# A change to a kernel

A Trainium2 kernel in raw Bass. Each change is traced through the code before it is run; then its result is given, and at the end why.

## The inputs

From the reference program:

~~~python
D_MODEL = 1024
BATCH = 1
SEQ = 1024
DEPTH = 1
ROPE_THETA = 500000.0
NORM_EPS = 1e-6
NEG_INF = -1e30
BLK = 128
A_HEADS = 8
HEAD_DIM = 64
A_ROT_DIM = HEAD_DIM // 4
DIL_PATTERNS = ((128, 1), (512, 4), (2048, 16))
A_WIDTH = A_HEADS * HEAD_DIM
B_HEADS = 8
MLA_Q_RANK = 256
MLA_KV_RANK = 128
MLA_NOPE = 64
MLA_ROPE = 32
MLA_V = 64
B_WIDTH = B_HEADS * MLA_V
MIX_WIDTH = A_WIDTH + B_WIDTH
IN_SPLITS = (A_WIDTH, A_WIDTH, A_WIDTH, MLA_Q_RANK, MLA_KV_RANK, MLA_ROPE)
IN_WIDTH = sum(IN_SPLITS)
PEER_HEADS = 8
PEER_NKEYS = 128
PEER_EXPERTS = PEER_NKEYS * PEER_NKEYS
PEER_QDIM = 256
PEER_TOPK = 16
PEER_CHUNK = 128
kernel_name = "hybrid_dilated_mla_peer_layer"
_drawn_inputs = setup_inputs
def setup_inputs(seed: int = 0) -> dict:
    key = jax.random.key(seed)
    ks = jax.random.split(key, 17)
    nrm = lambda k, shape, scale: jax.random.normal(k, shape, jnp.float32) * scale
    gain = lambda k, shape: 1.0 + 0.02 * jax.random.normal(k, shape, jnp.float32)
    x = jax.random.normal(ks[0], (BATCH, SEQ, D_MODEL), jnp.float32)
    offset = jax.random.randint(ks[1], (BATCH, 1), 0, 1024, dtype=jnp.int32)
    positions = (jnp.arange(SEQ, dtype=jnp.int32)[None, :] + offset).astype(jnp.int32)
    return {
        "x": x,
        "positions": positions,
        "g_mix": gain(ks[2], (DEPTH, D_MODEL)),
        "w_in": nrm(ks[3], (DEPTH, D_MODEL, IN_WIDTH), D_MODEL ** -0.5),
        "g_cq": gain(ks[4], (DEPTH, MLA_Q_RANK)),
        "w_uq": nrm(ks[5], (DEPTH, MLA_Q_RANK, B_HEADS * (MLA_NOPE + MLA_ROPE)), MLA_Q_RANK ** -0.5),
        "g_ckv": gain(ks[6], (DEPTH, MLA_KV_RANK)),
        "w_ukv": nrm(ks[7], (DEPTH, MLA_KV_RANK, B_HEADS * (MLA_NOPE + MLA_V)), MLA_KV_RANK ** -0.5),
        "w_out": nrm(ks[8], (DEPTH, MIX_WIDTH, D_MODEL), MIX_WIDTH ** -0.5),
        "g_ffn": gain(ks[9], (DEPTH, D_MODEL)),
        "w_pq": nrm(ks[10], (DEPTH, D_MODEL, PEER_HEADS * PEER_QDIM), D_MODEL ** -0.5),
        "sub_keys": nrm(ks[11], (DEPTH, PEER_HEADS, 2, PEER_NKEYS, PEER_QDIM // 2), (PEER_QDIM // 2) ** -0.5),
        "u_emb": nrm(ks[12], (DEPTH, PEER_EXPERTS, D_MODEL), D_MODEL ** -0.5),
        "v_emb": nrm(ks[13], (DEPTH, PEER_EXPERTS, D_MODEL), PEER_HEADS ** -0.5),
        "g_final": gain(ks[14], (D_MODEL,)),
    }
def setup_inputs(seed=0):
    import zlib
    import numpy as np
    out = dict(_drawn_inputs(seed))
    spreads = {}
    factors = {'g_mix': 4.135, 'g_cq': 7.603, 'g_ckv': 4.954, 'g_final': 8.261, 'g_ffn': 8.0}
    for name, (base, spread) in spreads.items():
        noise = np.random.default_rng([zlib.crc32(name.encode()), seed]).standard_normal(out[name].shape)
        drawn = base * np.exp(spread * noise) if base else spread * noise
        out[name] = __import__('jax').numpy.asarray(drawn.astype(out[name].dtype))
    for name, factor in factors.items():
        out[name] = (out[name] * factor).astype(out[name].dtype)
    return out
~~~

## The kernel

This version passes the check below. Parts that the changes do not touch are left out, as marked.

~~~python
from contextlib import ExitStack
import concourse.bass as bass
from concourse import mybir
P = 128
SEQ = 1024
D = 1024
NT = SEQ // P
KD = D // P
BANK = 512
HA, EA, ROT_A = 8, 64, 16
HM, NOPE, ROPE, VM = 8, 64, 32, 64
EM = NOPE + ROPE
QR, KR = 256, 128
WA = HA * EA
IN_W = 3 * WA + QR + KR + ROPE
UQ_W = HM * EM
UKV_W = HM * (NOPE + VM)
C_AT = 3 * WA
KV_AT = C_AT + QR
KR_AT = KV_AT + KR
MQ, MK, MV = 0, HM * EM, 2 * HM * EM
SM_W = 2 * HM * EM + HM * VM
NF = ROPE // 2
EPS = 1e-6
PH, NKEY, PQ, TOPK = 8, 128, 256, 16
HALFQ = PQ // 2
RUN = [TOPK // (a + 1) for a in range(TOPK)]
RUN_AT = [sum(RUN[:a]) for a in range(TOPK)]
# ... lines 29 to 34 stand in the diff
FT = T0 // P
NDT = NT - FT
HALF_AT = T0 % P
CH = 2
PRE = 16
PRE_STEP, PRE_AT = 8, 3
ACT_BANKS = (TD + BANK - 1) // BANK
ACT_COLS = TD // ACT_BANKS
TWO_PI_HI = 6.28125
TWO_PI_LO = 1.9353071795864769e-3
ROUND = 12582912.0
BIG = 1e30
ONE = 1
LOWEST = -3.0e38
f32 = mybir.dt.float32
f32r = mybir.dt.float32r
bf16 = mybir.dt.bfloat16
i32 = mybir.dt.int32
u32 = mybir.dt.uint32
ALU = mybir.AluOpType
ACT = mybir.ActivationFunctionType
AX = mybir.AxisListType.X
class Own:
    def __init__(self, eng, sem):
        self.eng, self.sem, self.n = eng, sem, 0
    def mark(self, ins):
        ins.then_inc(self.sem, 1)
        self.n += 1
        return self.n
    def link(self, ins):
        self.mark(ins)
        self.eng.wait_ge(self.sem, self.n)
    def sync(self):
        self.eng.wait_ge(self.sem, self.n)
    def restart(self):
        if self.n:
            self.eng.wait_ge(self.sem, self.n)
            self.eng.sem_clear(self.sem)
        self.n = 0
def open_counts(nc, sems):
    with nc.Block() as block:
        @block.sync
        def _(sp):
# ... lines 78 to 109 left out
def project_in(core, heads_a, heads_m, mask, mask_in):
    nc, ps, res = core.nc, core.ps, core.res
    I = core.i
    with ExitStack() as ctx:
# ... lines 114 to 123 left out
        turn = sb("turn", [P, NT, NF])
# ... lines 125 to 161 left out
        def _(sp):
            def load_x(n):
                sp.dma_start(res[:, 2 * n:2 * n + 2, :], x_v[:, 2 * n:2 * n + 2, :]).then_inc(x_in[n], 16)
            def first_heads(dst, src, i, at, dim, sent):
                for t, a, w in zip(dst, at, (dim, dim, EA)):
# ... lines 167 to 265 left out
        def _(dve):
            own = Own(dve, core.dve_own)
            dve.sem_inc(chunk_out, SLOTS)
            def row_norms(n):
                dve.wait_ge(ss_ready, ONE + n + 1)
                own.link(nc.vector.tensor_scalar(ss[:, :], ss[:, :], 1.0 / D, EPS, ALU.mult, ALU.add))
# ... lines 272 to 296 left out
            for s, quarter in ((0, 0.25), (1, 0.0)):
                r = trig[:, s, :, :]
                own.link(nc.vector.tensor_scalar(turn[:, :, :], ang[:, :, :], 0.15915494309189535, quarter,
                                                 ALU.mult, ALU.add))
                own.link(nc.vector.tensor_scalar_add(turn[:, :, :], turn[:, :, :], ROUND))
                own.link(nc.vector.tensor_scalar_add(turn[:, :, :], turn[:, :, :], -ROUND))
                own.link(nc.vector.scalar_tensor_tensor(out=r, in0=turn[:, :, :], scalar=-TWO_PI_HI,
                                                        in1=ang[:, :, :], op0=ALU.mult, op1=ALU.add))
                own.link(nc.vector.scalar_tensor_tensor(out=r, in0=turn[:, :, :], scalar=-TWO_PI_LO,
                                                        in1=r, op0=ALU.mult, op1=ALU.add))
                own.link(nc.vector.tensor_scalar(r, r, 2 * 3.14159265358979 * quarter, 3.1415925,
                                                 ALU.add, ALU.min))
# ... lines 309 to 312 left out
            def rotate(k, i, x1, x2, heads, step, o1=None, o2=None, copies=1):
# ... lines 314 to 325 left out
                own.mark(nc.vector.tensor_tensor(x2 if o2 is None else o2, t[2], t[3], ALU.add))
                own.sync()
            def mean_squares(n, k):
                dve.wait_ge(css_ready, ONE + n * 2 + k + 1)
                own.mark(nc.vector.tensor_scalar(ssc[:, k, 0:1], ssc[:, k, 0:1], 1.0 / QR, EPS, ALU.mult, ALU.add))
                own.mark(nc.vector.tensor_scalar(ssc[:, k, 1:2], ssc[:, k, 1:2], 1.0 / KR, EPS, ALU.mult, ALU.add))
# ... lines 332 to 438 left out
def attend(core, mixT, mask, nat_a, nat_m, w_out, w_out_in):
    nc, ps = core.nc, core.ps
    PAIRS_A, PAIRS = HA // 2, (HA + HM) // 2
    STEPS = PAIRS * NT
    UNITS = 2 * STEPS
    OUT_BANK = 6
    with ExitStack() as ctx:
        sb, new_sem = core.scope(ctx)
        made = []
        def sem(name):
            made.append(new_sem(name))
# ... lines 450 to 479 left out
        def v_loads(p):
            return sum(v_place(x) == v_place(p) and x not in (0, PAIRS_A) for x in range(p + 1))
# ... lines 482 to 486 left out
        def pieces_before(p):
            return sum(len(pieces(x)) for x in range(p))
        def head_steps(p):
            first = (3, 4, 5, 6) if in_a(p) else (0, 0, 1, 2, 3, 4, 5, 6)
            return [(p - 1) * NT + i for i in first]
# ... lines 492 to 494 left out
        def pieces_by(s):
            return len(pieces(0)) + sum(len(due(x)) for x in range(s + 1))
# ... lines 497 to 499 left out
        def fills_before(s):
            return sum(len(fills(x)) for x in range(s))
# ... lines 502 to 507 left out
        def _(sp):
            tiles_a = core.scr_a.rearrange("(i p) n -> p i n", p=P)
            tiles_m = core.scr_m.rearrange("(i p) n -> p i n", p=P)
            def load_qk(p):
                need(sp, head_turned, pieces_before(p))
                q, k, _ = natural(p)
                at = p if in_a(p) else p - PAIRS_A
                w = 2 * dim(p)
                tiles, q_at, k_at = (tiles_a, 0, WA) if in_a(p) else (tiles_m, MQ, MK)
                for dst, c in ((q, q_at + at * w), (k, k_at + at * w)):
# ... lines 518 to 536 left out
        def _(pe):
# ... lines 538 to 570 left out
            def turn(s, k, f):
# ... lines 572 to 601 left out
            for s in range(STEPS):
                if s + 1 < STEPS:
                    scores(s + 1)
                for f in range(len(fills(s))):
                    turn(s, 0, f)
                    turn(s, 1, f)
# ... lines 608 to 656 left out
        def _(dve):
            def masked(s, k):
# ... lines 659 to 662 left out
                nc.vector.tensor_tensor_reduce(
                    out=sm[:, k, 0:nk], in0=ps[:, 2 * k:2 * k + 2, :].rearrange("p b n -> p (b n)")[:, 0:nk],
                    in1=mask[:, int(not in_a(p)), (NT - 1 - i) * P:], scale=1.0, scalar=3.0e38, op0=ALU.add, op1=ALU.min,
# ... lines 666 to 690 left out
def project_out(core, mix, w_out, w_out_in, hn_hi, hn_lo, w_raw, keys, pq_in):
    nc, ps, res = core.nc, core.ps, core.res
    with ExitStack() as ctx:
# ... lines 694 to 739 left out
        def _(pe):
# ... lines 741 to 755 left out
            def pair(n, first, last):
                multiply(n, 0)
                if not first:
# ... lines 759 to 765 left out
        def _(act):
# ... lines 767 to 780 left out
            def pair(n, first, last):
                norms(n, 0)
                if not first:
# ... lines 784 to 790 left out
        def _(dve):
            own = Own(dve, core.dve_own)
            def add(n, k):
                dve.wait_ge(y_done, ONE + n * 2 + k + 1)
                h = row(res, n, k)
                nc.vector.tensor_tensor(h, split_banks(k).rearrange("p b n -> p (b n)"), h, ALU.add
                                        ).then_inc(h_ready, 1)
            def normalise(n, k):
                dve.wait_ge(hss_ready, ONE + n * 2 + k + 1)
                own.link(nc.vector.tensor_scalar(ss[:, k:k + 1], ss[:, k:k + 1], 1.0 / D, EPS, ALU.mult, ALU.add))
# ... lines 801 to 812 left out
            def low(n, k):
                dve.wait_ge(hi_ready, ONE + n * 2 + k + 1)
                at = slice((n * 2 + k) * P, (n * 2 + k + 1) * P)
                nc.vector.tensor_tensor(hn_lo[:, :, at], full[:, k, :, :], hn_hi[:, :, at].bitcast(f32), ALU.subtract
                                        ).then_inc(lo_ready, 1)
            def pair(n, first, last):
                add(n, 0)
                if not first:
                    copy_full(n - 1, 1)
                normalise(n, 0)
                if not first:
                    low(n - 1, 1)
                add(n, 1)
# ... lines 826 to 833 left out
def route(core, hn_hi, hn_lo, w_raw, keys, slotT, eid, eidT, sgate):
    nc, ps = core.nc, core.ps
    NS = PH * TOPK
# ... lines 837 to 840 left out
    NEAR_AT = [sum(NEAR[:a]) for a in range(HALF)]
    NN = sum(NEAR)
    with ExitStack() as ctx:
# ... lines 844 to 857 left out
        at = sb("at", [P, NT, TOPK], bf16)
# ... lines 859 to 871 left out
        slot = sb("slot", [P, 3, NDT, NS])
        eid_f = sb("eid_f", [P, GT, NS])
        eid0 = sb("eid0", [P, GT, NS], i32)
        gate0 = sb("gate0", [P, GT, NS])
# ... lines 876 to 878 left out
        parked, packed = sem("parked"), sem("packed")
# ... lines 880 to 896 left out
        def _(sp):
# ... lines 898 to 922 left out
            for dst, src in ((eid, eid0), (sgate, gate0)):
                for half in range(2):
                    for part in range(2):
                        sp.dma_start(dst[part * UNIT:(part + 1) * UNIT, :, half, :],
                                     src[half * UNIT:(half + 1) * UNIT, :, part * UNIT:(part + 1) * UNIT]
# ... lines 928 to 1013 left out
        def _(act):
# ... lines 1015 to 1104 left out
            for i in range(NDT):
                act.wait_ge(slotT_done, i + 1)
                skip = 0 if i else HALF_AT
                first = i * P - (HALF_AT if i else 0)
                nc.scalar.activation(slotT[:, :, first:first + P - skip],
                                     ps[:, i % 2, 0:3 * P].rearrange("p (z t) -> p z t", z=3)[:, :, skip:],
                                     ACT.Copy).then_inc(slotT_ready, 1)
        def pair_sums(eng, own, dst, src):
            for a in range(8):
                own.mark(eng.tensor_tensor(dst[:, :, RUN_AT[a]:RUN_AT[a] + RUN[a]],
                                           src[:, 0, :, a:a + 1].to_broadcast([P, NT, RUN[a]]),
                                           src[:, 1, :, 0:RUN[a]], ALU.add))
            own.mark(eng.tensor_tensor(dst[:, :, RUN_AT[8]:], src[:, 0, :, 8:16],
                                       src[:, 1, :, 0:1].to_broadcast([P, NT, 8]), ALU.add))
            own.sync()
        def near_sums(eng, own):
            for a in range(HALF):
                own.mark(eng.tensor_tensor(near[:, :, NEAR_AT[a]:NEAR_AT[a] + NEAR[a]],
                                           top_key[:, 0, :, a:a + 1].to_broadcast([P, NT, NEAR[a]]),
                                           top_key[:, 1, :, 0:NEAR[a]], ALU.add))
# ... lines 1125 to 1148 left out
        def _(dve):
# ... lines 1150 to 1177 left out
            def look(h, q):
                if not isinstance(h, int) or h * NQ + q >= 2:
                    dve.wait_ge(found_ready, ONE + h * NQ + q - 1)
                for z in range(2):
                    c = (NN, NC_)[z]
                    nc.vector.tensor_tensor(
                        hits[z][:, q % 2, :, :, :],
                        at[:, q * QT:(q + 1) * QT, z * HALF:(z + 1) * HALF].rearrange("p i (o k) -> p i o k", o=1)
# ... lines 1186 to 1188 left out
            def total(h, q):
                dve.wait_ge(found_ready, ONE + h * NQ + q + 1)
                near_f, far = (founds[z][:, :, :, :] for z in range(2))
                def fold(t, keep, at):
                    own.mark(nc.vector.tensor_tensor(t[:, :, 0:keep, :], t[:, :, 0:keep, :], t[:, :, at:at + keep, :],
                                                     ALU.add))
# ... lines 1195 to 1198 left out
                nc.vector.tensor_reduce(expert[:, q * QT:(q + 1) * QT, 0:HALF],
                                        near_f[:, :, 0:NN // 2, :].rearrange("p i c k -> p i k c"), AX, ALU.add
                                        ).then_inc(summed, 1)
                own.sync()
                nc.vector.tensor_reduce(expert[:, q * QT:(q + 1) * QT, HALF:],
                                        far[:, :, 0:13, :].rearrange("p i c k -> p i k c"), AX, ALU.add
                                        ).then_inc(summed, 1)
            def finish_gates(h):
                dve.wait_ge(ex_ready, ONE + h + 1)
                own.link(nc.vector.tensor_reduce(den[:, :], ex[:, :, :], AX, ALU.add))
# ... lines 1209 to 1214 left out
                total(h, 0)
            def finish_keys(h):
                total(h, 1)
# ... lines 1218 to 1226 left out
            def head(h, b, first=False, split_next=True):
                for z in range(2):
# ... lines 1229 to 1236 left out
                    if not first:
                        (finish_gates, finish_keys)[z](h - 1)
                if not first:
# ... lines 1240 to 1246 left out
                own.mark(nc.vector.tensor_copy(at[:, :, :], at_u[:, :, :]))
# ... lines 1248 to 1254 left out
            head(0, 0, first=True)
# ... lines 1256 to 1285 left out
def spread_gates(core, slotT, outer):
    nc, ps = core.nc, core.ps
    OCT = 8
    TU = BANK // NKEY
    NB = OCT // TU
    BUFS = 2
    PS_BUFS = 4
    EDGES = [0, *range(P - HALF_AT, TD + 1, P)]
# ... lines 1294 to 1296 left out
    with ExitStack() as ctx:
        sb, new_sem = core.scope(ctx)
        made = []
        def sem(name):
            made.append(new_sem(name))
# ... lines 1302 to 1307 left out
        first = sb("first", [P, BUFS, OCT, NKEY])
# ... lines 1309 to 1324 left out
        def _(sp):
# ... lines 1326 to 1330 left out
            assert NDT % 2 == 1
# ... lines 1332 to 1343 left out
        def _(dve):
# ... lines 1345 to 1349 left out
            for n in range(NOCT):
# ... lines 1351 to 1358 left out
                for t in range(OCT):
                    at = n * OCT + t
                    nc.vector.tensor_scalar(first[:, b, t, :], iota_f[:, :], flat[:, 0, at:at + 1], flat[:, 2, at:at + 1],
                                            ALU.is_equal, ALU.mult).then_inc(first_ready, 1)
                dve.wait_ge(ones_ready, n + 1)
                nc.vector.tensor_copy(second[:, b, ON_ACT:, :], one2[:, b, :, ON_ACT:].rearrange("p i t -> p t i")
                                      ).then_inc(second_dve, 1)
            for c in range(CH):
                lead.split_u(nc, dve, c)
        @block.tensor
        def _(pe):
            for n in range(NOCT):
                b, bank = n % BUFS, NB * (n % PS_BUFS)
                pe.wait_ge(first_ready, (n + 1) * OCT)
                pe.wait_ge(second_act, n + 1)
                pe.wait_ge(second_dve, n + 1)
                need(pe, gates_out, n - PS_BUFS + 1)
                for t in range(OCT):
                    slot = ps[:, bank + t // TU, :].rearrange("p (i t) -> p t i", t=TU)[:, t % TU, :]
                    last = nc.tensor.matmul(slot, first[:, b, t, :], second[:, b, t, :], start=True, stop=True)
                last.then_inc(spread_done, 1)
        @block.scalar
        def _(act):
            def widen(n):
                b = n % BUFS
                act.wait_ge(ones_ready, n + 1)
                need(act, spread_done, n - BUFS + 1)
                nc.scalar.activation(second[:, b, 0:ON_ACT, :], one2[:, b, :, 0:ON_ACT].rearrange("p i t -> p t i"),
                                     ACT.Copy).then_inc(second_act, 1)
            def copy_out(n):
                tile = max(k for k in range(NDT) if EDGES[k] <= n * OCT)
                at, bank = n * OCT - EDGES[tile], NB * (n % PS_BUFS)
                if at == 0:
                    need(act, sent[tile % 2], 16 * (tile // 2))
                act.wait_ge(spread_done, n + 1)
                nc.scalar.activation(
                    gates[tile % 2][:, :, at:at + OCT].rearrange("p j (u t) -> p j u t", u=NB),
                    ps[:, bank:bank + NB, :].rearrange("p u (j t) -> p j u t", t=TU), ACT.Copy).then_inc(gates_out, 1)
            widen(0)
            for n in range(NOCT):
                if n + 1 < NOCT:
                    widen(n + 1)
                else:
                    for c in range(CH):
                        lead.copy_u(nc, act, c)
                copy_out(n)
            act.wait_ge(gates_out, NOCT)
# ... lines 1406 to 1427 stand in the diff
    FILLS = KD
    ACTS, COLS = ACT_BANKS, ACT_COLS
    OUT_AT, OUT_PAIRS = 2, 2
    SUM_AT = 6
    NS = UNITS * UNIT
    STRIPS = 4
    ROWS = UNIT // STRIPS
    WIDE = P // STRIPS
# ... lines 1436 to 1446 stand in the diff
    assert len(late_units) <= 1
    in_loop = [x for x in range(UNITS) if x == 0 or CLOSE[x - 1] + 3 < NG]
    TILES = [(P - HALF_AT, 0), *((P, P - HALF_AT + i * P) for i in range(NDT - 1))]
    with ExitStack() as ctx:
        sb, new_sem = core.scope(ctx)
        made = []
        def sem(name):
            made.append(new_sem(name))
            return made[-1]
        late = lambda name, shape, dt=f32: ctx.enter_context(nc.sbuf_tensor(name, shape, dt, side="right"))
        hn_hi, hn_lo, u_raw, u_hi, u_lo, v_raw = (lead.hn_hi, lead.hn_lo, lead.u_raw, lead.u_hi, lead.u_lo,
                                                  lead.v_raw)
        hn_in, u_in, v_in, last_sent = lead.hn_in, lead.u_in, lead.v_in, lead.last_sent
        u_hi_ready, u_lo_ready = lead.u_hi_ready, lead.u_lo_ready
        w = sb("w", [P, CH, TD])
        v_hi, v_lo = sb("v_hi", [P, CH, D], f32r), sb("v_lo", [P, CH, D], f32r)
        w_hi, w_lo = sb("w_hi2", [P, 2, CH, TD], f32r), sb("w_lo2", [P, 2, CH, TD], f32r)
        acc = sb("acc", [P, KD, TD])
        norm_ss, norm_r = sb("norm_ss", [P, UNITS + NDT]), sb("norm_r", [P, UNITS + NDT])
        rows, tail, gain = late("rows", [P, 2, D]), late("tail", [P, D]), late("gain", [P, D])
        early = late("early", [P, TD])
        u_ring, v_ring = late("u_ring", [P, U_RING, D]), late("v_ring", [P, V_RING, D])
        junk = late("junk_e", [P, D], bf16)
        dots, coef, coefT = late("dots", [P, 2, UNIT]), late("coef", [P, 2, P]), late("coefT", [P, UNIT])
        strip = late("strip", [P, 2, STRIP])
        tail_in, tail_zero, early_in, gain_in, unit_sent, y_sent, rest_in = (sem(x) for x in (
            "tail_in", "tail_zero", "early_in", "gain_in", "unit_sent", "y_sent", "rest_in"))
        rows_in = [sem(f"rows_in{r}") for r in range(2)]
        ss_ready, ms_ready, rms_ready, y_ready = (sem(x) for x in ("ss_ready_f", "ms_ready_f", "rms_ready_f", "y_ready_f"))
        gate_in = [sem(f"gate_in{c}") for c in range(CH)]
        u_row_in = [sem(f"u_row_in{r}") for r in range(U_RING)]
        v_row_in = [sem(f"v_row_in{r}") for r in range(V_RING)]
        act_done, gelu_ready = sem("act_done"), sem("gelu_ready")
        w_ready, w_hi_ready, w_lo_ready, v_hi_ready, v_lo_ready = (sem(x) for x in (
            "w_ready", "w_hi_ready", "w_lo_ready", "v_hi_ready", "v_lo_ready"))
        out_done, added, dot_ready, row_gelu, coef_ready = (sem(x) for x in (
            "out_done", "added", "dot_ready", "row_gelu", "coef_ready"))
        coef_turned, coefT_ready, strip_zero, strip_ready, sums_done, sums_added = (sem(x) for x in (
            "coef_turned", "coefT_ready", "strip_zero", "strip_ready", "sums_done", "sums_added"))
        acc_turned, rest_added = sem("acc_turned"), sem("rest_added")
        clear_counts(nc, made)
        block = ctx.enter_context(nc.Block())
        v_v = core.i["v_rows"].rearrange("(i j) d -> j i d", j=NKEY)
# ... lines 1490 to 1494 left out
        def reals(n):
            return sum(place(m) is None for m in range(n))
        def before(n):
            n -= CH
            while n >= 0 and place(n) is not None:
                n -= CH
            return n
        def turns(g):
            return [x for x in range(UNITS) if g == TURN[x]]
# ... lines 1504 to 1508 left out
        def _(sp):
            out_v = core.out.rearrange("b (i p) d -> p (b i) d", p=P)
            def load_u(g, c):
                n = g * CH + c
                if g < NG and place(n) is None:
# ... lines 1514 to 1517 left out
            def load_gate(g, c):
                if g < NG:
# ... lines 1520 to 1522 left out
            def load_early(g, c):
                k = place(g * CH + c)
                if g < NG and k is not None:
                    need(sp, w_ready, (k - 1) * PRE_STEP + PRE_AT + 1 if k else 0)
                    sp.dma_start(early[:, :], core.scr_act[k]).then_inc(early_in, 16)
            def load_v(g, c):
                if g < NG:
# ... lines 1530 to 1532 left out
            def load_rows(x):
                if x < UNITS:
                    need(sp, dot_ready, (x - 1) * UNIT)
                    src = core.scr_rows[x % 2 * UNIT:(x % 2 + 1) * UNIT, x // 2, :]
                    for h in range(2):
                        sp.dma_start(rows[h * UNIT:(h + 1) * UNIT, x % 2, :], src).then_inc(rows_in[x % 2], 16)
            def load_tail(x):
                if x < UNITS:
                    sp.wait_ge(tail_zero, 1)
                    need(sp, unit_sent, 16 * STRIPS * x)
                    for k in range(STRIPS):
                        at = x % 2 * UNIT + k * ROWS
                        sp.dma_start(tail[k * WIDE:k * WIDE + ROWS, :], core.scr_h[at:at + ROWS, x // 2, :]
                                     ).then_inc(tail_in, 16)
            def store_unit(x):
                sp.wait_ge(y_ready, x + 1)
                for k in range(STRIPS):
                    at = x % 2 * UNIT + k * ROWS
                    sp.dma_start(out_v[at:at + ROWS, x // 2, :], tail[k * WIDE:k * WIDE + ROWS, :]
# ... lines 1552 to 1572 left out
            for g in range(NG):
# ... lines 1574 to 1581 left out
                for x in turns(g):
# ... lines 1583 to 1587 left out
            sp.wait_ge(dot_ready, NS)
            for x, (n, at) in enumerate(TILES):
# ... lines 1590 to 1599 left out
        def _(pool):
# ... lines 1601 to 1604 left out
            def gather_u(n):
                x, k = n // UNIT, n % UNIT
# ... lines 1607 to 1610 left out
            def gather_v(m):
                x, t = m // UNIT, m % UNIT % STRIPS * ROWS + m % UNIT // STRIPS
                need(pool, sums_done, (m - V_RING) // STRIPS + 1)
                col = x % 2 * UNIT + t
                pool.indirect_dma_start(v_ring[:, m % V_RING, :], None, core.i["v_rows"],
                                        bass.IndirectOffsetOnAxis(eidT[:, x // 2, col:col + 1], 0)
                                        ).then_inc(v_row_in[m % V_RING], 16)
            u = v = 0
            for g in range(1, NG):
                nu, nv = u_by[g] - u_by[g - 1], v_by[g] - v_by[g - 1]
                for e in range(nu + nv):
                    if (u - u_by[g - 1]) * (nu + nv) <= e * nu and u < u_by[g]:
                        gather_u(u)
                        u += 1
                    else:
                        gather_v(v)
                        v += 1
        @block.tensor
        def _(pe):
            def activations(g, c):
                n = g * CH + c
                if g >= NG or place(n) is not None:
                    return
                pe.wait_ge(u_hi_ready, reals(n) + 1)
                pe.wait_ge(u_lo_ready, reals(n) + 1)
                need(pe, w_ready, n)
                terms = [(x, y, j) for j in range(KD) for x, y in ((u_hi, hn_hi), (u_hi, hn_lo), (u_lo, hn_hi))]
                for a in range(ACTS):
                    for m, (x, y, j) in enumerate(terms):
                        last = nc.tensor.matmul(ps[:, a, 0:COLS], x[:, c, j, :], y[:, j, a * COLS:(a + 1) * COLS],
                                                start=m == 0, stop=m == len(terms) - 1)
                last.then_inc(act_done, 1)
            def out(g, fills):
                b = g % 2
                pe.wait_ge(w_hi_ready, (g + 1) * CH)
                pe.wait_ge(w_lo_ready, (g + 1) * CH)
                pe.wait_ge(v_hi_ready, (g + 1) * CH)
                pe.wait_ge(v_lo_ready, (g + 1) * CH)
                for f in fills:
                    F = g * FILLS + f
                    need(pe, added, F - OUT_PAIRS + 1)
                    terms = [(x, y, c) for c in range(CH) for x, y in ((v_hi, w_hi), (v_hi, w_lo), (v_lo, w_hi))]
                    for m, (x, y, c) in enumerate(terms):
                        for a in range(ACTS):
                            last = nc.tensor.matmul(ps[:, OUT_AT + F % OUT_PAIRS * 2 + a, 0:COLS],
                                                    x[:, c, f * P:(f + 1) * P], y[:, b, c, a * COLS:(a + 1) * COLS],
# ... lines 1657 to 1668 stand in the diff
                if i == 0:
                    need(pe, sums_added, x)
                if q % PIECE == 0:
                    pe.wait_ge(strip_ready, p + 1)
                for k in range(STRIPS):
                    n = q * STRIPS + k
                    pe.wait_ge(v_row_in[n % V_RING], 16 * (n // V_RING + 1))
                for half in range(2):
                    for k in range(STRIPS):
                        n = q * STRIPS + k
                        at = (k * PIECE + i % PIECE) * WIDE + WIDE - 1 - i
                        last = nc.tensor.matmul(ps[k * WIDE:(k + 1) * WIDE, SUM_AT + half, :],
                                                strip[:, p % 2, at:at + WIDE],
                                                v_ring[:, n % V_RING, half * BANK:(half + 1) * BANK],
                                                start=i == 0, stop=i == ROWS - 1)
                last.then_inc(sums_done, 1)
            nexts = [0]
            def catch_up(rows_by):
                while (nexts[0] + 1) * STRIPS <= rows_by:
                    sums(nexts[0])
                    nexts[0] += 1
            def turn_acc(x):
                n, at = TILES[x]
                if x == 0:
                    pe.wait_ge(added, NG * FILLS)
                need(pe, rest_added, x - 2)
                for j in range(KD):
                    last = nc.tensor.transpose(ps[0:n, x % 3 * 2 + j // 4, j % 4 * P:(j % 4 + 1) * P],
                                               acc[:, j, at:at + n], core.ident[:, :])
                last.then_inc(acc_turned, 1)
            pe.wait_ge(hn_in, 32)
# ... lines 1700 to 1713 stand in the diff
        def order(x, dense):
            return UNITS + x if dense else x
        @block.scalar
        def _(act):
            def copy_u(g, c):
                n = g * CH + c
                if g < NG and place(n) is None:
                    act.wait_ge(u_in[c], 16 * sum(place(m) is None for m in range(c, n + 1, CH)))
                    if before(n) >= 0:
                        act.wait_ge(act_done, reals(before(n)) + 1)
                    nc.scalar.activation(u_hi[:, c, :, :], u_raw[:, c, :].rearrange("p (j e) -> p j e", e=P),
                                         ACT.Copy).then_inc(u_hi_ready, 1)
            def gelu(g, c):
                if g < NG and place(g * CH + c) is None:
                    act.wait_ge(act_done, reals(g * CH + c) + 1)
                    nc.scalar.activation(ps[:, 0:ACTS, 0:COLS], ps[:, 0:ACTS, 0:COLS], ACT.Gelu).then_inc(gelu_ready, 1)
            def copy_w(g, c):
                if g < NG:
                    act.wait_ge(w_ready, g * CH + c + 1)
                    need(act, out_done, (g - 1) * FILLS)
                    nc.scalar.activation(w_hi[:, g % 2, c, :], w[:, c, :], ACT.Copy).then_inc(w_hi_ready, 1)
            def copy_v(g, c):
                act.wait_ge(v_in[c], 16 * (g + 1))
                need(act, out_done, g * FILLS)
                nc.scalar.activation(v_hi[:, c, :], v_raw[:, c, :], ACT.Copy).then_inc(v_hi_ready, 1)
            def unit_gelu(x):
                act.wait_ge(dot_ready, (x + 1) * UNIT)
                nc.scalar.activation(dots[:, x % 2, :], dots[:, x % 2, :], ACT.Gelu).then_inc(row_gelu, 1)
            def chunk(g, c):
                gelu(g, c)
                copy_u(g + 1, c)
                copy_w(g, c)
            def square(x, dense):
                o = order(x, dense)
                if dense:
                    act.wait_ge(rest_added, x + 1)
                else:
                    act.wait_ge(sums_added, x + 1)
                need(act, ss_ready, o)
                n = TILES[x][0] if dense else P
                src = rest(x)[0:n, :] if dense else tail[:, :]
                nc.scalar.activation(junk[0:n, :], src, ACT.Square, accum_out=norm_ss[0:n, o:o + 1]).then_inc(ss_ready, 1)
# ... lines 1756 to 1762 left out
            for g in range(NG):
                for x in turns(g):
# ... lines 1765 to 1780 left out
        def _(dve):
            own = Own(dve, core.dve_own)
            def split_u(g, c):
                if g < NG and place(g * CH + c) is None:
                    dve.wait_ge(u_hi_ready, reals(g * CH + c) + 1)
                    nc.vector.tensor_tensor(u_lo[:, c, :, :], u_raw[:, c, :].rearrange("p (j e) -> p j e", e=P),
                                            u_hi[:, c, :, :].bitcast(f32), ALU.subtract).then_inc(u_lo_ready, 1)
            def gated(g, c):
                if g < NG:
                    dve.wait_ge(gate_in[c], 16 * (g + 1))
                    if place(g * CH + c) is not None:
                        dve.wait_ge(early_in, 16 * (place(g * CH + c) + 1))
                        nc.vector.tensor_tensor(w[:, c, :], early[:, :], w[:, c, :], ALU.mult).then_inc(w_ready, 1)
                        return
                    dve.wait_ge(gelu_ready, reals(g * CH + c) + 1)
                    half = w[:, c, :].rearrange("p (a t) -> p a t", a=ACTS)
                    nc.vector.tensor_tensor(half, ps[:, 0:ACTS, 0:COLS], half, ALU.mult).then_inc(w_ready, 1)
            def split_w(g, c):
                if g < NG:
                    dve.wait_ge(w_hi_ready, g * CH + c + 1)
                    nc.vector.tensor_tensor(w_lo[:, g % 2, c, :], w[:, c, :], w_hi[:, g % 2, c, :].bitcast(f32),
                                            ALU.subtract).then_inc(w_lo_ready, 1)
            def split_v(g, c):
                dve.wait_ge(v_hi_ready, g * CH + c + 1)
                nc.vector.tensor_tensor(v_lo[:, c, :], v_raw[:, c, :], v_hi[:, c, :].bitcast(f32), ALU.subtract
                                        ).then_inc(v_lo_ready, 1)
            def add(g, f):
                if g < 0:
                    return
                F = g * FILLS + f
                dve.wait_ge(out_done, F + 1)
                at = OUT_AT + F % OUT_PAIRS * 2
                into = acc[:, f, :].rearrange("p (a t) -> p a t", a=ACTS)
                if g == 0:
                    nc.vector.tensor_copy(into, ps[:, at:at + 2, 0:COLS]).then_inc(added, 1)
                else:
                    need(dve, added, F - FILLS + 1)
                    nc.vector.tensor_tensor(into, ps[:, at:at + 2, 0:COLS], into, ALU.add).then_inc(added, 1)
            def dot(n):
                x, k = n // UNIT, n % UNIT
                if k == 0:
                    dve.wait_ge(rows_in[x % 2], 32 * (x // 2 + 1))
                dve.wait_ge(u_row_in[n % U_RING], 16 * (n // U_RING + 1))
                u = u_ring[:, n % U_RING, :]
                nc.vector.tensor_tensor_reduce(out=u, in0=u, in1=rows[:, x % 2, :], scale=1.0, scalar=0.0,
                                               op0=ALU.mult, op1=ALU.add, accum_out=dots[:, x % 2, k:k + 1]
                                               ).then_inc(dot_ready, 1)
# ... lines 1828 to 1834 stand in the diff
                need(dve, coef_turned, x - 1)
                twice = lambda t: t.rearrange("p (o k) -> p o k", o=1).to_broadcast([P, 2, UNIT])
# ... lines 1837 to 1843 stand in the diff
                    half = slice(h * UNIT, (h + 1) * UNIT)
                    own.mark(nc.vector.tensor_copy(coefT[half, :], ps[half, at, half]))
                own.sync()
                dve.sem_inc(coefT_ready, 1)
            def write_strip(g):
                for p in range(UNITS * PIECES):
                    if WROTE[p] == g:
                        b = p % PIECES
                        if p == 0:
                            dve.wait_ge(strip_zero, 1)
                        dve.wait_ge(coefT_ready, p // PIECES + 1)
                        need(dve, sums_done, (p - 1) * PIECE)
                        nc.vector.tensor_copy(
                            strip[:, p % 2, WIDE - 1:STRIP - 1:WIDE].rearrange("p (q r) -> p q r", q=STRIPS),
                            coefT[:, :].rearrange("p (q m) -> p q m", q=STRIPS)[:, :, b * PIECE:(b + 1) * PIECE]
                        ).then_inc(strip_ready, 1)
            def close(x):
                dve.wait_ge(sums_done, (x + 1) * ROWS)
                dve.wait_ge(tail_in, 16 * STRIPS * (x + 1))
                nc.vector.tensor_tensor(tail[:, :], ps[:, SUM_AT:SUM_AT + 2, :].rearrange("p b n -> p (b n)"),
                                        tail[:, :], ALU.add).then_inc(sums_added, 1)
            def add_rest(x):
                n = TILES[x][0]
                if x == 0:
                    dve.wait_ge(rest_in, 16 * NDT)
                dve.wait_ge(acc_turned, x + 1)
                at = x % 3 * 2
                nc.vector.tensor_tensor(rest(x)[0:n, :], ps[0:n, at:at + 2, :].rearrange("p b n -> p (b n)"),
                                        rest(x)[0:n, :], ALU.add).then_inc(rest_added, 1)
            def mean(x, dense):
                o = order(x, dense)
                n = TILES[x][0] if dense else P
                dve.wait_ge(ss_ready, o + 1)
                nc.vector.tensor_scalar(norm_ss[0:n, o:o + 1], norm_ss[0:n, o:o + 1], 1.0 / D, EPS, ALU.mult, ALU.add
                                        ).then_inc(ms_ready, 1)
            def scale(x, dense):
                o = order(x, dense)
                n = TILES[x][0] if dense else P
                y = rest(x)[0:n, :] if dense else tail[:, :]
                dve.wait_ge(rms_ready, o + 1)
                own.link(nc.vector.reciprocal(norm_r[0:n, o:o + 1], norm_r[0:n, o:o + 1]))
                nc.vector.scalar_tensor_tensor(out=y, in0=y, scalar=norm_r[0:n, o:o + 1], in1=gain[0:n, :],
                                               op0=ALU.mult, op1=ALU.mult).then_inc(y_ready, 1)
            gated(0, 0)
            split_u(1, 0)
            split_w(0, 0)
# ... lines 1890 to 1922 stand in the diff
                    scale(x, False)
            add(NG - 1, FILLS - 1)
            for x in late_units:
                close(x)
            for x in range(NDT):
                add_rest(x)
                if x:
                    mean(x - 1, True)
                    scale(x - 1, True)
                else:
                    for y in late_units:
                        mean(y, False)
                        scale(y, False)
            mean(NDT - 1, True)
            scale(NDT - 1, True)
def layer(nc, ins, out):
    with ExitStack() as ctx, ExitStack() as outer:
        core = Core(nc, ctx, ins, out)
        with ExitStack() as mid:
            sb, sem = core.scope(mid)
            core.res = sb("res", [P, NT, D])
            att = ExitStack()
            right = lambda name, shape: att.enter_context(nc.sbuf_tensor(name, shape, f32, side="right"))
            mask = right("mask", [P, 2, SEQ])
            heads = {"a": [right(f"{x}_a", [P, NT, 2 * EA]) for x in ("qn", "kn", "vn")],
                     "m": [right(f"{x}_m", [P, NT, 2 * w]) for x, w in (("qn", EM), ("kn", EM), ("vn", VM))]}
            mask_in, w_out_in = sem("mask_in"), sem("w_out_in")
            clear_counts(nc, (mask_in, w_out_in))
            project_in(core, heads["a"], heads["m"], mask, mask_in)
            mix = sb("mix_turned", [P, KD, SEQ])
            w_out = sb("w_out", [P, KD, D])
            attend(core, mix, mask, heads["a"], heads["m"], w_out, w_out_in)
            att.close()
            hidden = outer.enter_context(ExitStack())
            hn_hi, hn_lo = (hidden.enter_context(nc.sbuf_tensor(n, [P, KD, SEQ], f32r, side="right"))
                            for n in ("hn_hi", "hn_lo"))
            w_raw = hidden.enter_context(nc.sbuf_tensor("w_raw", [P, KD, PQ], f32, side="right"))
            keys = hidden.enter_context(nc.sbuf_tensor("keys", [P, 2, 2, HALFQ], f32, side="right"))
            pq_in = outer.enter_context(nc.semaphore("pq_in"))
            clear_counts(nc, (pq_in,))
            project_out(core, mix, w_out, w_out_in, hn_hi, hn_lo, w_raw, keys, pq_in)
        with ExitStack() as peer:
            eid = peer.enter_context(nc.sbuf_tensor("eid", [P, GT, 2, UNIT], i32))
            eidT = peer.enter_context(nc.sbuf_tensor("eidT", [P, GT, P], i32))
            sgate = peer.enter_context(nc.sbuf_tensor("sgate", [P, GT, 2, UNIT], f32))
# ... lines 1968 to 2014 left out
~~~

## The check

Each version is built for the chip and then run in the instruction-level simulator with its race detector on. The run must end, and the outputs must be finite and agree with the reference within bounds. A version can fail by a data race, a semaphore race, a deadlock, NaN or inf, wrong values, a read of memory that it has not written, or a refusal by the build. The simulator fills memory that was never written with NaN and refuses most reads of bytes that still belong to an earlier tile. The race detector takes semaphore waits and drains, with what follows from them, as order. Queue order serves between TensorE's matmuls and transposes, except in the row-tile case below; on another engine it does not order a compute instruction's write after an earlier compute instruction's read, whatever the distance. It also counts as data races, when nothing orders them, two engines on one PSUM bank and 32-partition quadrant, reads included; two matmuls from different row tiles of one tiling mode into one bank and quadrant; and two Pool instructions in which different Q7 cores both read or both write the same 16 partitions, the cores being counted from each operand's start partition. A wait on an engine's compute instruction covers its earlier compute instructions. Most reads of SBUF or PSUM bytes last written under another tensor's name are refused, padding included.

## Change 1, to the kernel above

~~~diff
--- before.py
+++ after.py
@@ -29,6 +29,7 @@
 NC_ = sum(RUN)
 NEXP = NKEY * NKEY
 UNITS, UNIT, PIECES = 7, 64, 4
+ROWS_A_GROUP, MOST_DOTS, LAST_ROWS = 15, 10, 16
 T0 = UNITS * UNIT
 TD = SEQ - T0
 GT = (T0 + P - 1) // P
@@ -1406,22 +1407,24 @@
             act.dma_start(core.scr_g.rearrange("j i t -> i j t")[:, LEAD:, EDGES[-2]:], gates[0][:, LEAD:, :]
                           ).then_inc(lead.last_sent[1], 16)
     return lead
-def plan(first, rate, most):
+def plan(groups):
     total = UNITS * UNIT
     turn, wrote = [], []
-    u_by, v_by = [0] * first, [0] * first
+    u_by, v_by = [0], [0]
     while v_by[-1] < total:
         g, u, v = len(u_by), u_by[-1], v_by[-1]
         if len(turn) < UNITS and u >= (len(turn) + 1) * UNIT and len(wrote) >= PIECES * len(turn):
             turn.append(g)
         ready = sum(UNIT for t in turn if t < g) - v
-        nv = min(ready, rate if u == total else rate // 8 * 4 + 4)
-        nu = min(total - u, most, rate - nv)
+        nu = min(total - u, 7 + g % 2 if ready else MOST_DOTS)
+        nv = min(ready, ROWS_A_GROUP - nu if nu else LAST_ROWS)
         while len(wrote) * (UNIT // PIECES) < v + nv:
             wrote.append(g)
         u_by.append(u + nu)
         v_by.append(v + nv)
-    return u_by, v_by, turn, wrote
+    spare = groups - len(u_by)
+    assert spare >= 0
+    return u_by + [total] * spare, v_by + [total] * spare, turn, wrote
 def run_experts(core, eid, eidT, sgate, lead):
     nc, ps = core.nc, core.ps
     NG = NKEY // CH
@@ -1436,11 +1439,7 @@
     PIECE = ROWS // PIECES
     STRIP = (STRIPS * PIECE + 1) * WIDE
     U_RING, V_RING = 4, 8
-    u_by, v_by, TURN, WROTE = plan(1, 15, 12)
-    assert len(u_by) <= NG
-    while len(u_by) < NG:
-        u_by.append(NS)
-        v_by.append(NS)
+    u_by, v_by, TURN, WROTE = plan(NG)
     CLOSE = [next(g for g in range(NG) if v_by[g] >= (x + 1) * UNIT) + 1 for x in range(UNITS)]
     early_units = [x for x in range(UNITS) if CLOSE[x] + 2 < NG]
     late_units = [x for x in range(UNITS) if x not in early_units]
@@ -1657,12 +1656,11 @@
                                                     start=m == 0, stop=m == len(terms) - 1)
                     last.then_inc(out_done, 1)
             def turn_coef(g, x):
-                F = g * FILLS
+                F = g * FILLS + FILLS // 2
                 need(pe, added, F - OUT_PAIRS + 1)
                 pe.wait_ge(coef_ready, x + 1)
                 nc.tensor.transpose(ps[:, OUT_AT + F % OUT_PAIRS * 2, 0:P], coef[:, x % 2, :], core.ident[:, :]
                                     ).then_inc(coef_turned, 1)
-                pe.wait_ge(coefT_ready, x + 1)
             def sums(q):
                 x, i = q // ROWS, q % ROWS
                 p = q // PIECE
@@ -1700,14 +1698,19 @@
             activations(0, 0)
             activations(0, 1)
             for g in range(NG):
+                old, new = (v_by[g - 1], v_by[g] - v_by[g - 1]) if g else (0, 0)
                 activations(g + 1, 0)
-                catch_up(v_by[g - 1] if g else 0)
+                catch_up(old)
+                out(g, range(FILLS // 2))
                 for x in turns(g):
                     turn_coef(g, x)
-                out(g, range(FILLS // 2))
+                catch_up(old + new // 4)
                 activations(g + 1, 1)
-                catch_up((v_by[g - 1] + v_by[g]) // 2 if g else 0)
+                catch_up(old + new // 2)
+                for x in turns(g):
+                    pe.wait_ge(coefT_ready, x + 1)
                 out(g, range(FILLS // 2, FILLS))
+                catch_up(old + new * 3 // 4)
             catch_up(NS)
             for x in range(NDT):
                 turn_acc(x)
@@ -1828,7 +1831,7 @@
             def some_dots(g, a, b):
                 if g:
                     n = u_by[g] - u_by[g - 1]
-                    for d in range(n * a // 14, n * b // 14):
+                    for d in range(n * a // 9, n * b // 9):
                         dot(u_by[g - 1] + d)
             def coefficients(x):
                 dve.wait_ge(row_gelu, x + 1)
@@ -1837,7 +1840,7 @@
                 nc.vector.tensor_tensor(coef[:, x % 2, :].rearrange("p (h k) -> p h k", h=2), twice(dots[:, x % 2, :]),
                                         twice(sgate[:, x // 2, x % 2, :]), ALU.mult).then_inc(coef_ready, 1)
             def take_coef(g, x):
-                at = OUT_AT + g * FILLS % OUT_PAIRS * 2
+                at = OUT_AT + (g * FILLS + FILLS // 2) % OUT_PAIRS * 2
                 dve.wait_ge(coef_turned, x + 1)
                 need(dve, strip_ready, x * PIECES)
                 for h in range(2):
@@ -1890,33 +1893,40 @@
             gated(0, 1)
             split_u(1, 1)
             split_w(0, 1)
-            H = FILLS // 2
             for g in range(NG):
                 add(g - 1, FILLS - 1)
                 write_strip(g)
-                some_dots(g, 0, 2)
+                some_dots(g, 0, 1)
                 split_v(g, 0)
+                some_dots(g, 1, 2)
                 split_v(g, 1)
                 for x in turns(g):
                     coefficients(x)
-                some_dots(g, 2, 6)
+                some_dots(g, 2, 3)
                 gated(g + 1, 0)
                 split_u(g + 2, 0)
                 split_w(g + 1, 0)
                 for x in closes(g):
                     close(x)
+                add(g, 0)
+                some_dots(g, 3, 4)
+                add(g, 1)
+                add(g, 2)
+                some_dots(g, 4, 5)
+                add(g, 3)
                 for x in turns(g):
                     take_coef(g, x)
-                for f in range(H):
-                    add(g, f)
-                some_dots(g, 6, 14)
+                some_dots(g, 5, 7)
                 gated(g + 1, 1)
                 split_u(g + 2, 1)
                 split_w(g + 1, 1)
                 for x in closes(g - 1):
                     mean(x, False)
-                for f in range(H, FILLS - 1):
-                    add(g, f)
+                add(g, 4)
+                some_dots(g, 7, 8)
+                add(g, 5)
+                add(g, 6)
+                some_dots(g, 8, 9)
                 for x in closes(g - 2):
                     if x == 0:
                         dve.wait_ge(gain_in, 16)
~~~

### Trace

1. The diff in order.
 - New constants `ROWS_A_GROUP, MOST_DOTS, LAST_ROWS = 15, 10, 16`.
 - `plan(groups)` sets new dot counts and row counts per group, and pads to `groups`; this feeds u_by, v_by, TURN, WROTE and CLOSE.
 - `turn_coef` moves its PSUM bank to that of fill 4 and loses `pe.wait_ge(coefT_ready, x + 1)`.
 - The PE loop puts `out(g, range(FILLS // 2))` before `turn_coef`, re-adds the coefT_ready wait before the second half, and gains catch_up calls at 1/4 and 3/4.
 - `some_dots` divides by 9; `take_coef` reads the new bank.
 - The DVE loop interleaves dots with adds and moves take_coef after `add(g, 3)`.

2. Constants: T0 = 448, TD = 576, so ACT_BANKS = 2, ACT_COLS = 288, NG = 64, FILLS = 8, ROWS = 16, PIECE = 4. No buffer changes size, so no space sum is needed.

3. `plan(64)` by hand.
 - Groups 1 to 8 have ready = 0, so nu = 10 and u_by[7] = 70; at g = 8, 70 >= 64, so TURN[0] = 8 and u_by[8] = 80.
 - From g = 9, odd groups take 8 dots and 7 rows, even groups 7 and 8. v_by[9..16] = 7, 15, 22, 30, 37, 45, 52, 60. u_by[15] = 133 with four pieces written, so TURN[1] = 16.
 - v_by[17..23] = 67, 75, 82, 90, 97, 105, 112. At g = 24 only 7 pieces are written (112 < 112 is false), so the turn waits; v_by[24] = 120 writes the eighth. TURN[2] = 25, v_by[25] = 127, and v_by[26] = 135.
 - Carried on the same way, TURN = 8, 16, 25, 33, 42, 50, 59. Dots end at g = 57 (u = 448, v = 367), then v = 383, 384, 400, 416, 432, 448 at g = 58 to 63. The length is 64, spare = 0, and the assert holds.
 - CLOSE = 18, 27, 35, 44, 52, 60, 64; late_units = [6], so its assert holds too.

4. Is the transpose's new bank free? F = 8g + 4 is even, so the bank is 2. Fill f = 2 used banks 2 and 3; `need(pe, added, F - OUT_PAIRS + 1)` asks for 8g + 3, which is `add(g, 2)` done. Fill 3 sits in banks 4 and 5. DVE's `at` in take_coef is the same bank 2. The next TensorE write there is fill 4, behind the re-added `pe.wait_ge(coefT_ready, x + 1)`, and `own.sync()` precedes that increment. The bank is ordered on both sides.

5. Can turn_coef and take_coef wait on each other? PE needs coef_ready, which DVE gives in `coefficients(x)` near the top of iteration g, and needs `add(g, 2)`, which precedes take_coef. take_coef then waits coef_turned, which PE issues after fills 0 to 3 only. Its strip_ready count 4x is met because plan demands `len(wrote) >= PIECES * len(turn)` before a turn. No cycle here.

6. Do the Pool gathers starve? With nu = 8, nv = 7 the u gathers fall at e = 0, 2, 4, 6, 8, 10, 12, 14. Before `gated(g + 1, 1)` DVE runs 8*7//9 = 6 dots, whose last gather follows five v gathers; the fifth, m = old + 4, needs floor(old/4) sums, exactly what `catch_up(old)` supplies. With 7 and 8 the count is 5 dots behind v gathers 0 to 4, the same bound. The later dots follow `add(g, 4)`, hence `catch_up(old + new // 2)`. The u ring's own wait lies in left-out lines; nothing printed stalls here.

7. Are strips written in time? write_strip(g) asks for (p - 1) * 4 sums, that is 16(p - 1) rows. A piece written at g has 16p < v_by[g], and nv <= 16, so this is below v_by[g - 1] and `catch_up(old)` reaches it. That closes.

8. Does the new `catch_up(old + new * 3 // 4)` ever cross a unit boundary? `sums(q)` with i = 0 does `need(pe, sums_added, x)`, and only `close(x - 1)` raises sums_added to x. The crossing group is CLOSE[x-1] - 1.
 - Unit 1, g = 17: old = 60, new = 7, target 65. q = 16 needs 68, so it does not run.
 - Unit 2, g = 26: old = 127, new = 8. The half call targets 131, so q = 31 (rows to 128) runs and q = 32 does not. The 3/4 call targets 127 + 6 = 133, and (32 + 1) * 4 = 132 <= 133, so `sums(32)` runs: x = 32 // 16 = 2, i = 0, and PE waits for sums_added >= 2 at the end of its iteration 26.

9. When does DVE give that increment? CLOSE[1] = 27, and `closes` itself is left out. The `CLOSE[x] + 2 < NG` test beside closes(g), closes(g - 1) and closes(g - 2) fixes it as the x with CLOSE[x] == g. So `close(1)` stands in DVE iteration 27, after `add(26, 7)`, write_strip, some dots, split_v and `gated(28, 0)`.
 - `add(26, 7)` passes, since PE issued fill 7 before the blocked call.
 - `gated(28, 0)` has n = 56. Early chunks are numbered k * PRE_STEP + PRE_AT = 8k + 3, as load_early's count `(k - 1) * PRE_STEP + PRE_AT + 1` shows. 56 is not one, so it runs `dve.wait_ge(gelu_ready, reals(56) + 1)`.
 - ACT raises that only after `act.wait_ge(act_done, reals(56) + 1)`, and that act_done comes from PE's `activations(28, 0)`, the first call of PE iteration 27, behind the blocked `sums(32)`.

10. Could anything break the circle? sums_added has one incrementer among the printed lines, close, and DVE executes its stream in program order, so close cannot overtake gated. The TensorE page lets only LDWEIGHTS be pulled ahead, while matmuls keep program order and the PE semaphore waits sit in the same stream. PE waits on close(1), DVE on ACT's gelu, ACT on PE. Before the change the loop took the end-of-group rows only by `catch_up(old)` after `activations(g + 1, 0)`, and that order stops protecting this call.

11. Weighing. The bank move, the coefT_ready wait, the gathers and the strips close. The 3/4 catch-up at group 26 is fixed by numbers alone and does not depend on timing, so a three-engine cycle at PE iteration 26 is forecast on every schedule. No earlier race was found to come before it.

Verdict before the run: it deadlocks (chance of passing: 3 in 100).

### Result

The version deadlocked.

~~~text
DeadlockException: Deadlock detected!
simulate(): machine quiescent with 9 timeline(s) still parked — deadlock:
  Core 0: DVE waits for ACT, ACT waits for PE, PE waits for DVE.
  The program has branches, so an instruction said to be still to come may never run.
  Core 0: DVE is stuck at I-33375 (TensorTensor, kernel.py:1800): gelu_ready (Sem135) is 49 and must be >= 50. ACT I-30940 (Activation, kernel.py:1732) would add 1, but ACT is stuck at it; 62 more instructions would add to it.
  Core 0: ACT is stuck at I-30940 (Activation, kernel.py:1732): act_done (Sem136) is 49 and must be >= 50. PE I-22015 (Matmult, kernel.py:1639) would add 1, but comes 59 instructions after I-21954, where PE is stuck; 62 more instructions would add to it.
  Core 0: PE is stuck at I-21954 (EventSemaphore, just before kernel.py:1678): sums_added (Sem119) is 1 and must be >= 2. DVE I-33382 (TensorTensor, kernel.py:1866) would add 1, but comes 4 instructions after I-33375, where DVE is stuck; 5 more instructions would add to it.
  Core 0: SP is stuck at I-11744 (EventSemaphore, just before kernel.py:1521): w_hi_ready (Sem133) is 56 and must be >= 57. ACT I-30946 (Activation, kernel.py:1737) would add 1, but comes 4 instructions after I-30940, where ACT is stuck; 71 more instructions would add to it.
  Core 0: PL is stuck at I-13853 (RegisterMove, 
~~~

## Trying a fix

Steps 8 to 10 hold: PE waits at 1678 for sums_added 2, DVE for gelu_ready 50, ACT for act_done 50. Group 43 repeats it: 255 + 21 // 4 = 260 admits `sums(64)`. The three-quarter target must stop at its unit's end; in these two groups only that call runs the next unit's first `sums`. The PL line is cut.

~~~diff
--- before.py
+++ after.py
@@ -1711,5 +1711,5 @@
                     pe.wait_ge(coefT_ready, x + 1)
                 out(g, range(FILLS // 2, FILLS))
-                catch_up(old + new * 3 // 4)
+                catch_up(min(old + new * 3 // 4, (old // UNIT + 1) * UNIT))
             catch_up(NS)
             for x in range(NDT):
~~~

The cap gives 128 at group 26 and 256 at group 43, so the first sums of units 2 and 4 wait until the next iteration, behind `activations(g + 1, 0)` and after DVE can reach `close`. Gathers keep their bound: the last dot needs floor((old + 2) / 4) sums, which the half call supplies. In a crossing group the quarter and half calls never reach the next unit's first `sums`. What remains is a fault in left-out ACT or SP lines, or in the late groups of 16 rows. Chance of passing: 82 in 100.

The patched version passed the check.

The run confirms that the capped call ends both stalls, and the check finds no second fault behind them; the patched version was not run on a chip. It cures the fault: by a recount the cap holds back one `sums` call in each of groups 26 and 43 and changes nothing elsewhere. That bit of early work is all it gives up, and no other printed call needs mending.

## Why change 1 failed

A wait must not stand before its own engine's instruction that the awaited increment depends on. The code sets that order; the Trainium skill's PSUM page adds that VectorE and ScalarE queues are strict FIFO and matmuls keep program order, so a chip would hang too. Before the change nv was `min(ready, 8)` while dots remained, so v met those units' ends exactly, and there was no three-quarter call.

The trace in hindsight. Steps 8 to 10 decided it and hold, save for one detail of step 8: at group 26 it is the quarter call, with target 129, that runs q = 31, and the half call then runs nothing. Step 8 stopped at the first crossing that runs; group 43 is the second. Steps 1, 4 and 11 speak of a new or moved bank, but 8g and 8g + 4 are both even, so the transpose uses bank 2 before and after the change; only its place among the fills moves. Step 9 inferred the left-out `closes`; the message bears it out, placing the needed TensorTensor 4 instructions after DVE's stuck one. Step 6 left the u ring's wait open, since its lines are not printed; the patched version ran to its end, so that wait stalls no group there.

To carry over. When a catch-up call is added or moved, or the plan's row counts change, find each call that runs a unit's first sums. Check that the `close` which those sums wait for does not depend on an activation PE issues after that call.
